# Two-layer transformer trunk with three gated attention branches and RMS norm

A Trainium2 kernel in Tile, and a series of changes to it. Each change is traced through the code, then its result is given.

The kernel keeps activations feature-major, 128 partitions by 512 tokens, and runs two layers of RMS norm, three attention branches, gating and an output projection, then a final norm. Each projection operand is split into a high and a low float32r part, and TensorE adds three products per term; its PSUM banks have the tags `mm`, `att` and `pv`, and VectorE and ScalarE evacuate them. The layers only fill a list `items`; a loop at the end walks it, tracing weight loads (`load`), splits (`split_to`) and each step's instructions. Half of the gate products go through `pair_steps`, which builds a two-by-two block product from seven half-size products. Every SBUF tile has a tag with a fixed number of slots; the framework's scheduler generates the semaphore waits and gives a slot to the next tile once every access of its holder is done.

## The inputs

The reference program's inputs, by name, type and shape:

~~~text
x: float32 [1, 512, 1024]
norm_g: float32 [2, 1024]
w_in: float32 [2, 1024, 6660]
b_forget: float32 [2, 4]
sinks: float32 [2, 6]
w_br_a: float32 [2, 256, 1024]
w_br_b: float32 [2, 384, 1024]
w_br_c: float32 [2, 384, 1024]
w_out: float32 [2, 1024, 1024]
final_norm_g: float32 [1024]
~~~

## The kernel

This version passes the check below. Parts that the changes do not touch are left out, as marked.

~~~python
from contextlib import ExitStack
import concourse.bass as bass
import concourse.tile as tile
from concourse import mybir
from concourse._compat import with_exitstack
F32 = mybir.dt.float32
F32R = mybir.dt.float32r
I32 = mybir.dt.int32
AF = mybir.ActivationFunctionType
ALU = mybir.AluOpType
P = 128
S = 512
D = 1024
L = 2
KT = 8
HD = 64
EPS = 1e-6
BIG = 1e30
COL = dict(qa=0, ka=256, va=512, fa=768, za=772, qb=1028, kb=1412, vb=1796, zb=2180,
           qc=2564, kc=2948, vc=3076, zc=3204, ga=3588, gb=4612, gc=5636)
NBR = (2, 3, 3)
CH = 520
URG = 200
LATE = (0, 1, 2, 3, 4, 5, 7, 6)
RING = 7
RINGH = 10
def _chunks():
    out = []
    for l in range(L):
        for k in range(KT):
            out.append((("v", l, k), 512))
        for j in range(4):
            out.append((("f", l, j), 520))
        cols = []
        for n, w in (("qa", 2), ("ka", 2), ("za", 2), ("qb", 3), ("kb", 3), ("zb", 3),
                     ("qc", 3), ("kc", 1), ("zc", 3), ("ga", 8), ("gb", 8), ("gc", 8)):
            cols += [COL[n] + P * i for i in range(w)]
        for c in cols:
            for h in range(2):
                out.append((("u", l, c, h), 512))
        for br in range(3):
            for i in range(8):
                out.append((("p", l, br, i), P * NBR[br]))
        for e in range(8):
            for h in range(2):
                out.append((("o", l, e, h), 512))
    return out
def _offsets():
    off, at = {}, 0
    for key, n in _chunks():
        off[key] = (at, n)
        at += P * n
    return off, at
@with_exitstack
def tile_trunk(ctx: ExitStack, tc: tile.TileContext, xT, wpk, gT, gfT, bfg, snk,
               mask_a, mask_b, mask_c, ident_d, upper_d, cos_d, sin_d, out):
    nc = tc.nc
    off, _ = _offsets()
    sb = ctx.enter_context(tc.tile_pool(name="sb", bufs=1))
    pp = ctx.enter_context(tc.tile_pool(name="pp", bufs=1, space=bass.MemoryType.PSUM))
    uid = [0]
    def T(shape, dt, tag, bufs=1):
        uid[0] += 1
        return sb.tile(shape, dt, tag=tag, name=f"{tag}_{uid[0]}", bufs=bufs)
    def PS(tag, bufs):
        uid[0] += 1
        return pp.tile([P, S], F32, tag=tag, name=f"{tag}_{uid[0]}", bufs=bufs)
    def mm_bank():
        return PS("mm", 3)
    def att_bank():
        return PS("att", 4)
    def pv_bank():
        return PS("pv", 1)
    def tmp():
        return T([P, S], F32, "tmp", 7)
    def y_slot(n, dt=F32R):
        return T([P, CH], dt, f"y{n}")[:, :S]
    def rd(ap):
        return ap.bitcast(F32)
    def const(src, shape, tag):
        t = T(shape, F32, tag)
        nc.sync.dma_start(t, src)
        return t
    g_sb = T([P, L, KT], F32, "g")
    nc.scalar.dma_start(g_sb, gT)
    x1d = tc.dram_tile([P, KT, S], F32, name="x1d")
    ones = T([P, 1], F32, "ones")
    nc.vector.memset(ones, 1.0)
    items = []
    def urgent(fn):
        def run():
            with tc.high_priority(URG):
                fn()
        return run
    def step(pe, chunks=()):
        items.append((list(chunks), pe))
    def do(*fns):
        for fn in fns:
            if fn is not None:
                items.append((None, fn))
    def mm3(ps, wh, wl, xh, xl, first, last, part=False):
        nc.tensor.matmul(ps, wh, xh, start=first, stop=False, skip_group_check=part)
        nc.tensor.matmul(ps, wh, xl, start=False, stop=False, skip_group_check=part)
        nc.tensor.matmul(ps, wl, xh, start=False, stop=last, skip_group_check=part)
    def unit(l, col):
        return [("u", l, col, h) for h in range(2)]
    def run_unit(HL, xh, xl, order=tuple(range(KT))):
        ps = mm_bank()
        for k in order:
            wh, wl = HL[k // 4]
            c = (k % 4) * P
            mm3(ps, wh[:, c:c + P], wl[:, c:c + P], xh[k], xl[k], k == order[0], k == order[-1])
        return ps
    XH, XL = [None] * KT, [None] * KT
    st = {}
    def split_x(x, l, k, parts=1):
# ... lines 117 to 120 left out
        for c in range(0, S, w):
            c = slice(c, c + w)
            nc.scalar.activation(XH[k][:, c], x[:, c], AF.Copy, scale=g)
        for c in range(0, S, w):
            c = slice(c, c + w)
            nc.vector.scalar_tensor_tensor(XL[k][:, c], x[:, c], g, rd(XH[k][:, c]),
                                           op0=ALU.mult, op1=ALU.subtract)
    def square_sum(x, k):
        if k == 0:
            st["acc"] = T([P, S], F32, "ys", 2)
            nc.scalar.activation(st["acc"], x, AF.Square)
        else:
            sq = tmp()
            nc.scalar.activation(sq, x, AF.Square)
            eng = nc.vector if k == KT - 1 else nc.gpsimd
            eng.tensor_tensor(st["acc"], st["acc"], sq, op=ALU.add)
    def rms_pe(_, tbs=range(4), accs=("acc",)):
        ps = st["ss"] = pv_bank()
        for n, tb in enumerate(tbs):
            for j, a in enumerate(accs):
                nc.tensor.matmul(ps[:, tb:tb + 1], st[a][:, n * P:(n + 1) * P], ones,
                                 start=j == 0, stop=j == len(accs) - 1)
    def rms_post(tbs=range(4)):
        c = slice(tbs[0], tbs[-1] + 1)
        v, t, vh = (T([P, 4], F32, n)[:, c] for n in ("rv", "rt", "rh"))
        seed = T([P, 4], I32, "r0")[:, c]
        st["r"] = T([P, 4], F32, "r")
        r = st["r"][:, c]
        nc.vector.tensor_scalar(v, st["ss"][:, c], 1.0 / D, EPS, op0=ALU.mult, op1=ALU.add)
        nc.vector.tensor_scalar(seed, v.bitcast(I32), -0.5, float(0x5F3759DF), op0=ALU.mult, op1=ALU.add)
        nc.vector.tensor_scalar(vh, v, -0.5, None, op0=ALU.mult)
        y = seed.bitcast(F32)
        for _ in range(3):
            nc.vector.tensor_tensor(t, y, y, op=ALU.mult)
            nc.vector.tensor_tensor(t, t, vh, op=ALU.mult)
            nc.vector.scalar_tensor_tensor(r, t, 1.5, y, op0=ALU.add, op1=ALU.mult)
            y = r
    def rms_root(tbs):
        c = slice(tbs[0], tbs[-1] + 1)
        v, t, y = (T([P, 4], F32, n)[:, c] for n in ("rv", "rt", "rh"))
        st["r"] = T([P, 4], F32, "r")
# ... lines 162 to 168 left out
    def root_warm():
        st["eps"] = T([P, 1], F32, "eps")
        nc.vector.memset(st["eps"], EPS)
        nc.scalar.activation(T([P, 1], F32, "warm"), ones, AF.Sqrt)
    def rbc_pe(_, tbs=range(4)):
        ps = st["rb"] = pv_bank()
        for n, tb in enumerate(tbs):
            nc.tensor.transpose(ps[:, n * P:(n + 1) * P],
                                st["r"][:, tb:tb + 1].to_broadcast([P, P]), st["ident"])
    def rbc_post():
        rbc = st["rbc"] = T([P, S], F32, "rbc")
        nc.scalar.copy(rbc, st["rb"])
    def v_item(l, k):
        def pe(HL):
            if k == 0:
                st["vb"] = [att_bank() for _ in range(4)]
            wh, wl = HL[0]
            for tb in range(4):
                xh, xl = XH[k][:, tb * P:(tb + 1) * P], XL[k][:, tb * P:(tb + 1) * P]
                ps = st["vb"][tb]
                nc.tensor.matmul(ps, xh, wh[:, :S], start=k == 0, stop=False)
                nc.tensor.matmul(ps, xh, wl[:, :S], start=False, stop=False)
                nc.tensor.matmul(ps, xl, wh[:, :S], start=False, stop=k == KT - 1)
        step(pe, [("v", l, k)])
    def vbc_evac():
        st["VB"] = []
        for tb in range(4):
            t = T([P, 8, P], F32R, f"vb{tb}")
            ps = st["vb"][tb].rearrange("p (h d) -> p h d", h=8)
            r = st["r"][:, tb:tb + 1]
            nc.scalar.activation(t[:, :, :HD], ps, AF.Copy, scale=r)
            nc.vector.scalar_tensor_tensor(t[:, :, HD:], ps, r, rd(t[:, :, :HD]),
                                           op0=ALU.mult, op1=ALU.subtract)
            st["VB"].append(t)
    def va_item(l):
        W = 260
# ... lines 205 to 215 left out
        def pe(HL):
            st["va"] = []
            for tb in range(4):
                ps = att_bank() if tb == 3 else mm_bank()
                one(HL, tb, ps)
                st["va"].append(ps)
        def post():
            st["VA"] = []
            f = st["f"] = T([P, 4, 4], F32, "f")
            for tb in range(4):
                t = T([P, 4, P], F32R, f"va{tb}")
                ps = st["va"][tb]
                p3 = ps[:, :256].rearrange("p (h d) -> p h d", h=4)
                r = st["r"][:, tb:tb + 1]
                nc.vector.scalar_tensor_tensor(f[:, tb, :], ps[:, 256:260], r,
                                               st["bf"][:, 4 * l:4 * l + 4],
                                               op0=ALU.mult, op1=ALU.add)
                nc.scalar.activation(t[:, :, :HD], p3, AF.Copy, scale=r)
                nc.vector.scalar_tensor_tensor(t[:, :, HD:], p3, r, rd(t[:, :, :HD]),
                                               op0=ALU.mult, op1=ALU.subtract)
                st["VA"].append(t)
            e = T([P, 4, 4], F32, "fe")
            nc.scalar.activation(e, f, AF.Abs)
            nc.scalar.activation(e, e, AF.Exp, scale=-1.0)
            nc.scalar.activation(e, e, AF.Ln, bias=1.0)
            lf = st["lf"] = T([P, 4, 4], F32, "lf")
            nc.vector.scalar_tensor_tensor(lf, f, 0.0, e, op0=ALU.min, op1=ALU.subtract)
# ... lines 243 to 254 left out
    def cum_post():
        c8 = T([P, 16], F32, "c8")
        ch = T([P, 16], F32R, "ch")
        cc = st["cc"] = T([P, 16, 2], F32, "cc")
        nc.vector.tensor_scalar(c8, st["cu"][:, 0:16], -8.0, None, op0=ALU.mult)
        nc.vector.tensor_copy(ch, c8)
        nc.vector.tensor_copy(cc[:, :, 0], rd(ch))
        nc.vector.tensor_tensor(cc[:, :, 1], c8, rd(ch), op=ALU.subtract)
    def crow_prep(p):
        cb = st["cb"] = T([P, 4, P], F32, "tmp", 7)
        cc = st["cc"].rearrange("p (b h) t -> p b h t", b=4)
        c4 = cb.rearrange("p b (w r) -> p b w r", w=4)
        for n, h in ((0, 2 * p + 1), (2, 2 * p)):
            nc.vector.tensor_copy(c4[:, :, n:n + 2, :],
                                  cc[:, :, h, :].unsqueeze(3).to_broadcast([P, 4, 2, 32]))
    def crow_item(p):
        def pe(_):
            ps = st["cr"] = mm_bank()
            for tb in range(4):
                nc.tensor.transpose(ps[:, tb * P:(tb + 1) * P], st["cb"][:, tb, :], st["ident"])
        def post():
            ps = st["cr"]
            nc.scalar.copy(st["K2", 2 * p][HD:, :], ps[HD:, :])
            nc.scalar.copy(st["K2", 2 * p + 1][:HD, :], ps[:HD, :])
        return pe, post
    def qk_tile():
        return T([P, S], F32R, "qk", 12)
    def plain(ps):
        t = tmp()
        nc.vector.tensor_tensor(t, ps, st["rbc"], op=ALU.mult)
        return t
    def rope_1(ps):
        x, sw, t = plain(ps), tmp(), tmp()
        for a, b in ((0, 32), (32, 0), (64, 96), (96, 64)):
            nc.sync.dma_start(sw[a:a + 32, :], x[b:b + 32, :])
        nc.gpsimd.tensor_tensor(t, x, st["cos"], op=ALU.mult)
        return t, sw
    def rope_2(t, sw):
        nc.vector.tensor_tensor(sw, sw, st["sin"], op=ALU.mult)
        nc.vector.tensor_tensor(t, t, sw, op=ALU.add)
# ... lines 295 to 315 left out
    def qk_item(l, kind, n, h):
# ... lines 317 to 319 left out
        def pe(HL):
            d["ps"] = run_unit(HL, XH, XL)
        def p1():
            if rope:
                d["t"], d["sw"] = rope_1(d["ps"])
            else:
                d["t"] = plain(d["ps"])
        def p2():
            fill(d["t"], h, True)
        def p3():
            rope_2(d["t"], d["sw"])
            fill(d["t"], h, False)
        return unit(l, COL[kind] + P * n), pe, p1, None if rope else p2, p3 if rope else None
    def z_item(l, kind, n, pair):
        d = {}
        def pe(HL):
            d["ps"] = run_unit(HL, XH, XL)
        def p1():
            zr = d["zr"] = tmp()
            nc.vector.scalar_tensor_tensor(zr, d["ps"], 0.25, st["rbc"], op0=ALU.mult, op1=ALU.mult)
            sz = st["sz", pair] = T([P, S], F32, "sz", 2)
            nc.scalar.activation(sz, zr, AF.Tanh, scale=2.0)
        def p2():
            sz = st["sz", pair]
            nc.vector.scalar_tensor_tensor(sz, sz, 1.0, d["zr"], op0=ALU.add, op1=ALU.mult)
        return unit(l, COL[kind] + P * n), pe, p1, p2, None
    NSB = (2, 2, 3, 4)
    def s_item(l, h):
# ... lines 348 to 355 left out
            def blk(ps, i, a, n):
                qs = slice(i * P, (i + 1) * P)
                nc.tensor.matmul(ps, q[:, qs], kh[:, a:a + n], start=True, stop=False)
                nc.tensor.matmul(ps, q2[:, qs], k2[:, a:a + n], start=False, stop=True)
# ... lines 360 to 375 left out
        def post():
            pt = st["P", h] = T([P, 1280], F32, "P", 2)
            ng = T([P, 4], F32, "ng", 2)
            den = T([P, 4], F32, "den", 2)
            at = 0
            blks = []
            for i in range(4):
                n = d["ps"][i].shape[-1]
                if band:
                    m = st["mc"][:, 256 - n:256]
                    init = st["nsnk"][:, l * 6 + h - 10:l * 6 + h - 9]
                else:
                    m = st["ma" if h < 4 else "mb"][:, 384 - P * i:512]
                    init = 3.0e38
                pb = pt[:, at:at + n]
                nc.vector.tensor_tensor_reduce(pb, d["ps"][i], m, -0.125, init, ALU.add, ALU.min,
                                               accum_out=ng[:, i:i + 1])
                nc.scalar.activation(pb, pb, AF.Exp, bias=ng[:, i:i + 1], scale=-1.0,
                                     accum_out=den[:, i:i + 1])
                blks.append(pb)
                at += n
            es = None
            if band:
                es = T([P, 4], F32, "es", 2)
                nc.scalar.activation(es, ng, AF.Exp, bias=st["snk"][:, l * 6 + h - 10:l * 6 + h - 9])
            d["x"] = (den, es, blks)
        def scale():
            den, es, blks = d["x"]
            if True:
                if band:
                    nc.vector.tensor_tensor(den, den, es, op=ALU.add)
                nc.vector.reciprocal(den, den)
                for i in range(4):
                    nc.vector.tensor_scalar(blks[i], blks[i], den[:, i:i + 1], None, op0=ALU.mult)
        return pe, post, scale
    def t_item(h):
        d = {}
        band = h >= 10
        def pe(_):
            pt = st["P", h]
            def tr(ps, c, src):
                nc.tensor.transpose(ps[:, c * P:(c + 1) * P], pt[:, src * P:(src + 1) * P], st["ident"])
            if band:
                b0, b1 = att_bank(), att_bank()
                diag = lambda i: 0 if i == 0 else 2 * i
                prev = lambda i: 2 * i - 1
                for c, s in enumerate((diag(3), diag(1), prev(2))):
                    tr(b0, c, s)
# ... lines 424 to 437 left out
        def post():
            for bk, n, o in d["bk"]:
                hh = st["PH"][:, o:o + n]
                nc.scalar.copy(hh, bk[:, :n])
                nc.vector.tensor_tensor(st["PL"][:, o:o + n], bk[:, :n], rd(hh), op=ALU.subtract)
        return pe, post
    def pv_item(l, h, pair):
# ... lines 445 to 458 left out
                for m, (j, o, q, n) in enumerate(plan):
                    nc.tensor.matmul(ps[:, q:q + n], v[j], src[:, o:o + n],
                                     start=w == 0 and m == 0, stop=w == 1 and m == 3)
        o = h % 2
        def copy():
            yl = d["yl"] = tmp()
            nc.scalar.copy(yl[:HD, :], d["ps"][HD:, :])
        def plus():
            if o == 0:
                st["ys"] = T([P, S], F32, "ys", 2)
            nc.vector.tensor_tensor(st["ys"][HD * o:HD * o + HD, :], d["ps"][:HD, :], d["yl"][:HD, :], op=ALU.add)
        def rest():
            ys = st["ys"]
            nc.vector.tensor_tensor(ys, ys, st["sz", pair], op=ALU.mult)
            if pair < 6:
                yh, yo = (y_slot((2 * pair + w) % 10) for w in range(2))
            else:
                yh, yo = (T([P, S], F32R, f"va{2 * pair - 12 + w}") for w in range(2))
            nc.scalar.copy(yh, ys)
            nc.vector.tensor_tensor(yo, ys, rd(yh), op=ALU.subtract)
            st["Y", pair] = (yh, yo)
        return pe, copy, plus, rest if o else None
    HT = S // 2
    T0, T1 = slice(0, HT), slice(HT, S)
    def sum_places(k):
        if k < 2:
            return tuple(T([P, 8, P], F32R, f"vb{2 * k + w}").rearrange("p h d -> p (h d)") for w in range(2))
        if k == 2:
            return st["PH"][:, P:P + 1024], st["PL"][:, P:P + 1024]
        return tuple(T([P, 1280], F32R, "P", 2)[:, :1024] for _ in range(2))
    def sums_load(l, *ks):
        def run():
            src = xT if l == 0 else x1d
            for k in ks:
                for kk in (k, k + 4):
                    t = st["xa", kk] = tmp()
                    nc.sync.dma_start(t, src[:, kk, :])
        return run
    def sums(l, k):
        def run():
            a, b = st["xa", k], st["xa", k + 4]
            for kk, t in ((k, a), (k + 4, b)):
                nc.scalar.activation(t, t, AF.Copy, scale=g_sb[:, l, kk:kk + 1])
            u, v = tmp(), tmp()
            nc.vector.tensor_tensor(u[:, T0], a[:, T1], b[:, T1], op=ALU.add)
            nc.vector.tensor_tensor(u[:, T1], u[:, T0], a[:, T0], op=ALU.subtract)
            nc.vector.tensor_tensor(v[:, T0], a[:, T0], a[:, T1], op=ALU.subtract)
            nc.vector.tensor_tensor(v[:, T1], b[:, T0], u[:, T1], op=ALU.subtract)
            h, lo = sum_places(k)
            for n, w in ((0, u), (1, v)):
                c = slice(n * S, n * S + S)
                nc.scalar.copy(h[:, c], w)
                nc.vector.tensor_tensor(lo[:, c], w, rd(h[:, c]), op=ALU.subtract)
            st["SH", k], st["SL", k] = h, lo
        return run
    def m_item(l, br, i):
        base = (0, 2, 5)[br]
        d = {}
        def pe(HL):
            d["g"] = run_unit(HL, XH, XL)
            ps = d["p"] = mm_bank()
            wh, wl = HL[2]
            n = NBR[br]
            for kk in range(n):
                yh, yo = st["Y", base + kk]
                mm3(ps, wh[:, kk * P:(kk + 1) * P], wl[:, kk * P:(kk + 1) * P], yh, yo,
                    kk == 0, kk == n - 1)
        def p1():
            gr = d["gr"] = tmp()
            nc.vector.tensor_tensor(gr, d["g"], st["rbc"], op=ALU.mult)
            nc.scalar.activation(gr, gr, AF.Tanh, scale=0.5)
        def p2():
            gr = d["gr"]
            if br == 0:
                m = st["M", i] = T([P, S], F32, "mg", 8)
                nc.vector.scalar_tensor_tensor(m, gr, 1.0, d["p"], op0=ALU.add, op1=ALU.mult)
                return
            m = st["M", i]
            nc.vector.scalar_tensor_tensor(gr, gr, 1.0, d["p"], op0=ALU.add, op1=ALU.mult)
            nc.vector.tensor_tensor(m, m, gr, op=ALU.add)
        return unit(l, COL["g" + "abc"[br]] + P * i) + [("p", l, br, i)], pe, p1, p2, None
    def pair_steps(l, br, i, last=False):
        base = (0, 2, 5)[br]
        n = NBR[br]
        d = {}
        now = urgent if br == 2 else (lambda fn: fn)
        def A(half, tok):
            return lambda k: (XH[k + 4 * half][:, tok], XL[k + 4 * half][:, tok])
        def Sm(m):
            c = slice((m - 1) * HT, m * HT)
            return lambda k: (st["SH", k][:, c], st["SL", k][:, c])
        def prod(bank, form, xf):
            def pe(HL):
                new = bank not in d
                if new:
                    d[bank] = att_bank()[:, :HT]
                wh, wl = HL[0]
                for k in range(4):
                    c = slice(k * P, (k + 1) * P)
                    xh, xl = xf(k)
                    mm3(d[bank], wh[:, c], wl[:, c], xh, xl, new and k == 0, k == 3,
                        bank != "c")
            step(pe, [("w", l, br, i, form)])
        def branch(u):
            def pe(HL):
                ps = d["p", u] = mm_bank()
                wh, wl = HL[0]
                for kk in range(n):
                    yh, yo = st["Y", base + kk]
                    mm3(ps, wh[:, kk * P:(kk + 1) * P], wl[:, kk * P:(kk + 1) * P], yh, yo,
                        kk == 0, kk == n - 1)
            step(pe, [("p", l, br, i + u)])
        def norm(u, c):
            def run():
                gr = d["g", u][:, c]
                nc.vector.tensor_tensor(gr, gr, st["rbc"][:, c], op=ALU.mult)
            return run
        def gate(u, c):
            def run():
                gr = d["g", u][:, c]
                nc.scalar.activation(gr, gr, AF.Tanh, scale=0.5)
            return run
        def merge(u, c):
            def run():
                gr = d["g", u][:, c]
                m = st["M", i + u][:, c]
                nc.vector.scalar_tensor_tensor(gr, gr, 1.0, d["p", u][:, c], op0=ALU.add, op1=ALU.mult)
                nc.vector.tensor_tensor(m, m, gr, op=ALU.add)
                if br < 2:
                    return
                if ("MH", i + u, l) not in d:
                    d["MH", i + u, l] = True
                    pair = []
                    for w in range(2):
                        q = 2 * (i + u) + w
                        pair.append(qk_tile() if q < 12 else y_slot(q - 8))
                    st["MH", i + u], st["ML", i + u] = pair
                mh, ml = st["MH", i + u][:, c], st["ML", i + u][:, c]
                nc.scalar.copy(mh, m)
                nc.vector.tensor_tensor(ml, m, rd(mh), op=ALU.subtract)
            return run
        def start():
            d["e"], d["e5"] = tmp(), tmp()
            d["g", 0], d["g", 1] = tmp(), tmp()
        def e1():
            start()
            nc.scalar.copy(d["e"][:, T0], d["a"])
        def c11():
            nc.vector.tensor_tensor(d["g", 0][:, T0], d["c"], d["e"][:, T0], op=ALU.add)
            norm(0, T0)()
        def e5():
            nc.scalar.copy(d["e5"][:, T0], d["b"])
        def e2():
            nc.scalar.copy(d["e"][:, T1], d["a"])
        def c12():
            nc.vector.tensor_tensor(d["g", 1][:, T0], d["b"], d["e"][:, T1], op=ALU.add)
        def c22():
            nc.vector.tensor_tensor(d["g", 1][:, T1], d["a"], d["e5"][:, T0], op=ALU.add)
            norm(1, slice(0, S))()
            gate(1, slice(0, S))()
        def c21():
            nc.vector.tensor_tensor(d["g", 0][:, T1], d["a"], st["rbc"][:, T1], op=ALU.mult)
            gate(0, T1 if last else slice(0, S))()
        prod("a", 0, A(0, T0))
        do(now(e1))
        prod("c", 1, A(1, T0))
        do(now(c11))
        prod("b", 2, Sm(1))
        do(now(e5))
        prod("a", 3, Sm(2))
        do(now(e2))
        branch(0)
        if last:
            do(now(gate(0, T0)), now(merge(0, T0)))
        prod("b", 4, Sm(4))
        do(now(c12))
        prod("a", 5, Sm(3))
        do(now(c22))
        branch(1)
        do(now(merge(1, slice(0, S))))
        prod("a", 6, A(1, T1))
        do(now(c21))
        do(now(merge(0, T1 if last else slice(0, S))))
    def load_res(e):
        t = st["xr", e] = T([P, S], F32, "sz", 2)
        nc.sync.dma_start(t, xT[:, e, :])
    def o_item(e):
        d = {}
        def pe(HL):
            if e == 0:
                load_res(0)
                load_res(1)
            d["ps"] = run_unit(HL, [st["MH", i] for i in range(8)], [st["ML", i] for i in range(8)], LATE)
        def post():
            x1 = tmp()
            nc.vector.tensor_tensor(x1, d["ps"], st["xr", e], op=ALU.add)
            if e + 2 < 8:
                load_res(e + 2)
            nc.sync.dma_start(x1d[:, e, :], x1)
            split_x(x1, 1, e)
            square_sum(x1, e)
        step(pe, [("o", 0, e, h) for h in range(2)])
        do(post)
    def load_half(n):
        hf, e = divmod(n, 8)
        t = st["xr", n] = T([P, S], F32, "sz", 2)[:, :HT]
        nc.sync.dma_start(t, x1d[:, e, hf * HT:(hf + 1) * HT])
    def last_item(hf, e):
        d = {}
        n = 8 * hf + e
        tok = slice(hf * HT, (hf + 1) * HT)
        def pe(HL):
            if n == 0:
                load_half(0)
                load_half(1)
            if hf == 0:
                st["WO", e] = HL
            ps = mm_bank()[:, :HT]
            for k in LATE:
                wh, wl = st["WO", e][k // 4]
                c = (k % 4) * P
                mm3(ps, wh[:, c:c + P], wl[:, c:c + P], st["MH", k][:, tok], st["ML", k][:, tok],
                    k == LATE[0], k == LATE[-1])
            d["ps"] = ps
        def post():
            if hf == 0:
                st["X2", e] = T([P, S], F32, "mg", 8)
            x2 = st["X2", e][:, tok]
            nc.vector.tensor_tensor(x2, d["ps"], st["xr", n], op=ALU.add)
            if n + 2 < 16:
                load_half(n + 2)
            acc = f"acc{hf}"
            if e == 0:
                st[acc] = T([P, S], F32, "ys", 2)[:, :HT]
                nc.scalar.activation(st[acc], x2, AF.Square)
            else:
                sq = tmp()[:, :HT]
                nc.scalar.activation(sq, x2, AF.Square)
                if e < KT - 1:
                    nc.vector.tensor_tensor(st[acc], st[acc], sq, op=ALU.add)
                else:
                    st[f"sq{hf}"] = sq
            nc.scalar.activation(x2, x2, AF.Copy, scale=st["gf"][:, e:e + 1])
        step(pe, [("o", L - 1, e, h) for h in range(2)] if hf == 0 else ())
        do(post)
    def store_half(hf):
        rbc = T([P, S], F32, "rbc")[:, :HT]
        nc.scalar.copy(rbc, st["rb"][:, :HT])
        for g in range(4):
            o = tmp()
            for j in range(2):
# ... lines 710 to 712 left out
                if e in (5, 7):
                    nc.gpsimd.tensor_tensor(ot, x2, rbc, op=ALU.mult)
                else:
                    nc.vector.tensor_tensor(ot, st["rb"][:, :HT], x2, op=ALU.mult)
            nc.sync.dma_start(out[:, hf, 2 * g:2 * g + 2, :], o.rearrange("p (e t) -> p e t", e=2))
    def last_projection():
# ... lines 719 to 723 left out
        for e in range(8):
            last_item(1, e)
            if e == 1:
                step(lambda _: rms_pe(_, h0, ("acc0", "sq0")))
                do(lambda: rms_root(h0))
            if e == 3:
                step(lambda _: rbc_pe(_, h0))
                do(lambda: store_half(0))
        step(lambda _: rms_pe(_, h1, ("acc1", "sq1")))
        do(lambda: rms_root(h1))
        step(lambda _: rbc_pe(_, h1))
        do(lambda: store_half(1))
    xs = [T([P, S], F32, "mg", 8) for _ in range(KT)]
    def solo(item):
        ch, pe, p1, p2, p3 = item
        step(pe, ch)
        do(p1, p2, p3)
    def layer(l):
        if l == 0:
            for k in range(KT):
                v_item(0, k)
        pe, post, ch = va_item(l)
# ... lines 746 to 751 left out
        def K(kind, n, h):
            return qk_item(l, kind, n, h)
        def Z(kind, n, pair):
            return z_item(l, kind, n, pair)
        def M(br, i):
            return m_item(l, br, i)
        qa = K("qa", 0, 0)
        step(qa[1], qa[0])
        step(cum_pe)
        do(cum_post, lambda: crow_prep(0), qa[2], qa[3])
        solo(K("ka", 0, 0))
        cr = crow_item(0)
        step(cr[0])
        do(cr[1])
        solo(Z("za", 0, 0))
        plan = {
            "b-1": [("qa", 1, 2)],
            "b0": [("ka", 1, 2)],
            "a1": [("za", 1, 1)],
            "b1": [("qb", 0, 4)],
            "a2": [("kb", 0, 4)],
            "b2": [("qb", 1, 6)],
            "a3": [("kb", 1, 6)],
            "b3": [("zb", 0, 2)],
            "a4": [("qb", 2, 8)],
            "b4": [("zb", 1, 3)],
            "a5": [("kb", 2, 8)],
            "b5": [(0, 0)],
            "a6": [(0, 1)],
            "b6": [("kc", 0, 100)],
            "a7": [("qc", 0, 10)],
            "b7": [(0, 2)],
            "a8": [("zb", 2, 4)],
            "b8": [("qc", 1, 12)],
            "a9": [("qc", 2, 14)],
            "b9": [(0, 3)],
            "a10": [(0, 4)],
            "b10": [("zc", 0, 5)],
            "a11": [(0, 5)],
            "b11": [],
            "a12": [(0, 6)],
            "b12": [],
            "a13": [("zc", 1, 6)],
            "b13": [],
            "a14": [("zc", 2, 7)],
            "b14": [],
            "a15": [(0, 7)],
            "b15": [],
            "a16": [(1, 0)],
            "b16": [(1, 1)],
        }
        def items_of(slot):
            out = []
            for p in plan[slot]:
                if len(p) == 2:
                    out.append(M(*p))
                else:
                    out.append((Z if p[0][0] == "z" else K)(*p))
            return out
        a3, b_prev, v_prev = [], [], None
        for h in range(17):
            A = items_of(f"a{h}") if h else []
            B = items_of(f"b{h}")
            if h:
                tpe, tpost = t_item(h - 1)
# ... lines 817 to 828 left out
            else:
                spe, spost, sscale = s_item(l, 0)
                step(spe)
                do(spost, sscale)
                solo(items_of("b-1")[0])
            if h < 15:
                spe, spost, sscale = s_item(l, h + 1)
# ... lines 836 to 849 left out
            a3 = [it[4] for it in A]
            if h == 0:
                do(lambda: crow_prep(1))
            for n, it in enumerate(B):
                step(it[1], it[0])
                if n + 1 < len(B):
                    do(it[2], it[3])
                    it = B[n] = it[:2] + (None, None) + it[4:]
            b_prev = B
            if h == 0:
                cr = crow_item(1)
                step(cr[0])
        for it in b_prev:
            do(it[2], it[3])
        do(sums(l, 0), sums_load(l, 1))
        solo(M(1, 2))
        do(sums(l, 1))
        solo(M(1, 3))
        for br, i in ((1, 4), (1, 6), (2, 0), (2, 2), (2, 4), (2, 6)):
            last = (br, i) == (2, 6)
            if l == 1 and last:
                do(lambda: ctx.enter_context(tc.manual_schedule()))
            pair_steps(l, br, i, last)
        if l + 1 < L:
            o_item(0)
            for e in range(1, 8):
                o_item(e)
                v_item(1, e - 1)
            v_item(1, 7)
        else:
            last_projection()
    for l in range(L):
        layer(l)
    seq = [c for it in items for c in it[0] or ()]
    where = {key: i for i, key in enumerate(seq)}
    raw, hl, busy = {}, {}, {}
    ptr = dict(load=0, split=0, used=0)
    LAST_O = ("o", L - 1)
    PAIRS = [k[2:4] for k in seq if k[0] == "w" and k[1] == 0 and k[4] == 0]
    def is_plain(key):
        return key[:2] in (("v", 0), ("f", 0), LAST_O)
    def block(key):
        o, w = off[key]
        return bass.AP(tensor=wpk.tensor, offset=wpk.offset + o, ap=[[w, P], [1, w]]), w
    def quarters(key):
        _, l, br, u, _ = key
        c = [COL["g" + "abc"[br]] + P * (u + w) for w in range(2)]
        return dict(B11=("u", l, c[0], 0), B12=("u", l, c[1], 0), B22=("u", l, c[1], 1), B21=("u", l, c[0], 1))
    def raw_slots(key):
        if key[0] == "w":
            n = PAIRS.index(key[2:4])
            if key[2:4] <= (2, 0):
                return ["qk"] * 4, ("p", key[1], 1, 0)
            return ([f"y{m}" for m in ((2, 3, 8, 9) if key[3] != 4 else (4, 5, 6, 7))],
                    ("p", key[1], 1, 7))
        if key[0] == "v":
            return [f"y{key[2]}"], None
        if key[0] == "f":
            return [f"y{(8 + key[2]) % 10}"], None
        n = (2 * key[2] + key[3]) % 8
        return [f"xh{n}" if n < 4 else f"xl{n - 4}"], ("w", key[1], 2, 6, 0)
    def free(tags, since):
        if since is not None and where[since] >= ptr["used"]:
            return False
        return all(t == "qk" or busy.get(t, -1) < ptr["split"] for t in tags)
    def places(key):
        n = 2 * key[2] + key[3] if key[:2] == LAST_O else 0
        h = T([P, CH], F32R, "wh", RINGH) if n < 10 else None
        if n < RING:
            return h, None
        if n < 10:
            return h, T([P, S], F32R, f"va{n - 7}")
        t = T([P, 2 * S], F32R, f"vb{n - 10}") if n < 14 else T([P, 1280], F32R, "P", 2)
        return t[:, :S], t[:, S:2 * S]
    def load(n):
        while ptr["load"] < min(n, len(seq)):
            i = ptr["load"]
            key = seq[i]
            if is_plain(key) or key[0] == "w" and key[4] == 0:
# ... lines 929 to 932 left out
                for tag, (name, k) in zip(tags, src.items()):
                    ap, w = block(k)
                    t = (T([P, S], F32, "qk", 12) if tag == "qk" else
                         T([P, CH if tag[0] == "y" else S], F32, tag))
                    raw[key[:4], name] = t
# ... lines 938 to 940 left out
            if not is_plain(key) and not (key[0] == "w" and key[4] in (2, 3, 5, 6)):
                k = key if key[0] != "w" else quarters(key)[{0: "B11", 1: "B21", 4: "B22"}[key[4]]]
                ap, w = block(k)
                nc.gpsimd.dma_start(hl[i][0][:, :w], ap)
            ptr["load"] += 1
    def source(key):
        if key[0] != "w":
            return raw.pop((key[:4], None))
        b11, b12, b21, b22 = (raw[key[:4], n][:, :S] for n in ("B11", "B12", "B21", "B22"))
        a, b, o = {2: (b12, b11, b11), 3: (b22, b11, b11), 5: (b22, b12, b12), 6: (b21, b11, b21)}[key[4]]
        nc.vector.tensor_tensor(o, a, b, op=ALU.subtract)
        return o
    def split_to(n):
        while ptr["split"] < min(n, ptr["load"]):
# ... lines 955 to 957 left out
            if lo is None:
                lo = T([P, CH], F32R, "wl", RING)
            hl[i] = (h, lo)
            if is_plain(key) or key[0] == "w" and key[4] in (2, 3, 5, 6):
                w = S if key[0] == "w" else off[key][1]
                r = source(key)
                (nc.vector.tensor_copy if i == 0 else nc.scalar.copy)(h[:, :w], r[:, :w])
                eng = nc.gpsimd if key[:2] == LAST_O and key[3] == 0 else nc.vector
                eng.tensor_tensor(lo[:, :w], r[:, :w], rd(h[:, :w]), op=ALU.subtract)
            else:
                k = key if key[0] != "w" else quarters(key)[{0: "B11", 1: "B21", 4: "B22"}[key[4]]]
                ap, w = block(k)
                nc.scalar.activation(lo[:, :w], rd(h[:, :w]), AF.Copy, scale=-1.0)
                nc.gpsimd.dma_start(lo[:, :w], ap, accum_op=ALU.add)
            ptr["split"] += 1
    warm = T([P, 1], F32, "warm")
    nc.scalar.activation(warm, ones, AF.Exp)
    cold = T([P, S], F32R, "qk", 12)
    nc.vector.memset(rd(cold), 0.0)
    ps = pv_bank()
    for _ in range(10):
        nc.tensor.matmul(ps, cold[:, :P], cold, start=True, stop=True)
    for k in range(KT):
        nc.sync.dma_start(xs[k], xT[:, k, :])
        load(min(k + 1, 5))
    split_x(xs[0], 0, 0, 2)
    split_to(1)
    split_x(xs[1], 0, 1)
    split_to(2)
    square_sum(xs[0], 0)
    nsnk = st["nsnk"] = T([P, 6 * L], F32, "nsnk")
    st["PH"] = T([P, 1408], F32R, "PH")
    st["PL"] = T([P, 1408], F32R, "PL")
    def load_consts():
        st["ident"] = const(ident_d, [P, P], "ident")
        st["cos"] = const(cos_d, [P, S], "cos")
        st["sin"] = const(sin_d, [P, S], "sin")
        st["upper"] = const(upper_d, [P, P], "upper")
        st["bf"] = const(bass.AP(tensor=bfg.tensor, offset=bfg.offset, ap=[[0, P], [1, 4 * L]]), [P, 4 * L], "bf")
        st["snk"] = const(bass.AP(tensor=snk.tensor, offset=snk.offset, ap=[[0, P], [1, 6 * L]]), [P, 6 * L], "snk")
        st["ma"] = const(mask_a, [P, S], "ma")
        st["mb"] = const(mask_b, [P, S], "mb")
        st["mc"] = const(mask_c, [P, 256], "mc")
        st["gf"] = const(gfT, [P, KT], "gf")
    pos = 0
    for n, (chunks, fn) in enumerate(items):
        if chunks is None:
            fn()
            continue
        end = pos + len(chunks)
        load(end)
        split_to(end)
        assert ptr["split"] >= end, seq[pos]
        fn([hl.pop(i) for i in range(pos, end)])
        ptr["used"] = end
        if n < KT - 1:
            if n + 2 < KT:
                split_x(xs[n + 2], 0, n + 2)
            square_sum(xs[n + 1], n + 1)
        if n == 4:
            load_consts()
            nc.vector.tensor_scalar(nsnk, st["snk"], -1.0, None, op0=ALU.mult)
            nc.gpsimd.memset(rd(st["PH"][:, :P]), 0.0)
            nc.gpsimd.memset(rd(st["PL"][:, :P]), 0.0)
        load(pos + RINGH if n > 4 else pos + 8)
        split_to(pos + RING)
        pos = end
def _consts():
# ... lines 1026 to 1035 left out
    ang = inv[:, None] * np.arange(S, dtype=f)[None, :]
    c, s = np.cos(ang), np.sin(ang)
    cos = np.concatenate([c, c, c, c]).astype(f)
    sin = np.concatenate([-s, s, -s, s]).astype(f)
    return dict(mask_a=ma, mask_b=mb, mask_c=mc, ident=np.eye(P, dtype=f),
                upper=np.triu(np.ones((P, P), f)), cos=cos, sin=sin)
def _pack(w_in, w_br, w_out):
    import numpy as np
    off, total = _offsets()
    flat = np.empty(total, w_in.dtype)
    def block(a):
        n, c = a.shape[0] // P, a.shape[1]
        return a.reshape(n, P, c).transpose(1, 0, 2).reshape(-1)
    for key, (o, n) in off.items():
        kind, l = key[:2]
        if kind == "v":
            r = slice(P * key[2], P * key[2] + P)
            a = np.concatenate([w_in[l, r, COL["vb"]:COL["vb"] + 384], w_in[l, r, COL["vc"]:COL["vc"] + 128]], 1)
        elif kind == "f":
# ... lines 1055 to 1063 left out
def kernel(x, norm_g, w_in, b_forget, sinks, w_br_a, w_br_b, w_br_c, w_out, final_norm_g):
# ... lines 1065 to 1070 left out
    arrays = dict(
        xT=x[0].T.reshape(KT, P, S).transpose(1, 0, 2),
        wpk=_pack(w_in, (w_br_a, w_br_b, w_br_c), w_out),
        gT=norm_g.reshape(L, KT, P).transpose(2, 0, 1),
# ... lines 1075 to 1081 left out
    for name, a in arrays.items():
        a = _np.ascontiguousarray(a)
        feed[f"in_{name}_dram"] = a
        args.append(nc.dram_tensor(f"in_{name}_dram", a.shape, mybir.dt.from_np(a.dtype), kind="ExternalInput").ap())
    args.append(nc.dram_tensor("out_0_dram", (P, 2, KT, S // 2), F32, kind="ExternalOutput").ap())
# ... lines 1087 to 1092 left out
~~~

## The check

Each version is built for the chip and then run in the instruction-level simulator with its race detector on. The run must end, and the outputs must be finite and agree with the reference within bounds. A version can fail by a data race (a PSUM bank conflict among them), a semaphore race, a deadlock, NaN or inf, wrong values, a read of memory that it has not written, or a refusal by the build. The simulator fills memory that was never written with NaN and refuses most reads of bytes that still belong to an earlier tile. Tile gives a tile its slot at its first write; tiles of one tag take their slots in the order in which the code first writes them, while other ready work may be reordered; a deadlock over slots is found when the kernel is built.

## Change 1, to the kernel above

~~~diff
--- before.py
+++ after.py
@@ -535,7 +535,17 @@
                 return
             m = st["M", i]
             nc.vector.scalar_tensor_tensor(gr, gr, 1.0, d["p"], op0=ALU.add, op1=ALU.mult)
+            if br == 1:
+                nc.gpsimd.tensor_tensor(m, m, gr, op=ALU.add)
+                return
             nc.vector.tensor_tensor(m, m, gr, op=ALU.add)
+            pair = []
+            for w in range(2):
+                n = 2 * i + w
+                pair.append(T([P, S], F32R, "qk", 12) if n < 12 else T([P, S], F32R, "y", 10))
+            nc.scalar.copy(pair[0], m)
+            nc.vector.tensor_tensor(pair[1], m, rd(pair[0]), op=ALU.subtract)
+            st["MH", i], st["ML", i] = pair
         return unit(l, COL["g" + "abc"[br]] + P * i) + [("p", l, br, i)], pe, p1, p2, None
     def pair_steps(l, br, i, last=False):
         base = (0, 2, 5)[br]
@@ -583,7 +593,7 @@
                 gr = d["g", u][:, c]
                 m = st["M", i + u][:, c]
                 nc.vector.scalar_tensor_tensor(gr, gr, 1.0, d["p", u][:, c], op0=ALU.add, op1=ALU.mult)
-                nc.vector.tensor_tensor(m, m, gr, op=ALU.add)
+                (nc.vector if last else nc.gpsimd).tensor_tensor(m, m, gr, op=ALU.add)
                 if br < 2:
                     return
                 if ("MH", i + u, l) not in d:
~~~

The branch-1 merge adds into `st["M", i]` move from VectorE to GpSimd, as do the `pair_steps` adds except in the last pair, and `m_item` gains a branch-2 tail splitting `m` into `qk` and `y` tiles. Two things are to be checked: whether the moved adds touch only SBUF and finish before `m` is read, and whether every tile `m_item` requests gets a slot within SBUF.

`m` is a tile of tag `mg` and `gr` a tile of tag `tmp`, both from pool `sb`, so each moved add reads and writes SBUF only. The PSUM operand, `d["p"]` or `d["p", u]`, is consumed before the add by `nc.vector.scalar_tensor_tensor`, which stays on VectorE. The Trainium skill's page "PSUM — Partial Sum Buffer" states that GpSimd cannot access PSUM; no moved instruction asks it to.

The scheduler sees `gr` written on VectorE and read on GpSimd, and `m` written on GpSimd and then read by `nc.scalar.copy(mh, m)` and the `ml` subtract, so it places waits on both sides. Those waits point backwards only: `load(end)` and `split_to(end)` trace a step's weights before its adds, and a prefetch by `load(pos + RINGH)` needs a `wh` slot last held by a chunk before `pos`.

`m_item` is built for `(0, 0)` to `(0, 7)` and `(1, 0)` to `(1, 3)`. Branch 0 returns early as before, and branch 1 returns after its GpSimd add, so `pair = []` is never reached. Tag `y` with 10 slots is never created and no extra `qk` tile is requested: the SBUF total is unchanged.

Verdict: it passes the check.

Result: the version passed the check.

## Change 2, to the kernel above

~~~diff
--- before.py
+++ after.py
@@ -541,7 +541,7 @@
         base = (0, 2, 5)[br]
         n = NBR[br]
         d = {}
-        now = urgent if br == 2 else (lambda fn: fn)
+        now = urgent
         def A(half, tok):
             return lambda k: (XH[k + 4 * half][:, tok], XL[k + 4 * half][:, tok])
         def Sm(m):
@@ -612,10 +612,14 @@
             nc.scalar.copy(d["e"][:, T1], d["a"])
         def c12():
             nc.vector.tensor_tensor(d["g", 1][:, T0], d["b"], d["e"][:, T1], op=ALU.add)
+            if last:
+                norm(1, T0)()
+                gate(1, T0)()
         def c22():
             nc.vector.tensor_tensor(d["g", 1][:, T1], d["a"], d["e5"][:, T0], op=ALU.add)
-            norm(1, slice(0, S))()
-            gate(1, slice(0, S))()
+            c = T1 if last else slice(0, S)
+            norm(1, c)()
+            gate(1, c)()
         def c21():
             nc.vector.tensor_tensor(d["g", 0][:, T1], d["a"], st["rbc"][:, T1], op=ALU.mult)
             gate(0, T1 if last else slice(0, S))()
@@ -674,11 +678,11 @@
             if hf == 0:
                 st["WO", e] = HL
             ps = mm_bank()[:, :HT]
-            for k in LATE:
+            for k in range(KT):
                 wh, wl = st["WO", e][k // 4]
                 c = (k % 4) * P
                 mm3(ps, wh[:, c:c + P], wl[:, c:c + P], st["MH", k][:, tok], st["ML", k][:, tok],
-                    k == LATE[0], k == LATE[-1])
+                    k == 0, k == KT - 1)
             d["ps"] = ps
         def post():
             if hf == 0:
~~~

Every pair's evacuations become urgent, the last pair normalises and gates the halves of `d["g", 1]` separately, and `last_item` accumulates in plain `k` order. Two things are to be checked: whether each half of `d["g", 1]` is normalised and gated exactly once before `merge(1, ...)` reads it, and whether the raised priority and new `k` order leave no cycle of waits over slots or engine queues.

In the last pair `c12` writes columns 0 to 255 of `d["g", 1]` and then runs `norm(1, T0)` and `gate(1, T0)`; `c22` writes columns 256 to 511 and runs both with `c = T1`. In the other pairs `c12` adds neither, and `c22` runs both once over `slice(0, S)`. `merge(1, slice(0, S))` is traced after `do(now(c22))` and `branch(1)`, so its read waits for both halves, each treated once.

`urgent` changes only the choice among ready instructions. No tile is added: a pair still has four `tmp` tiles against 7 slots, first written in the order `e`, `g0`, `e5`, `g1`, and every input was traced earlier. Priority therefore creates no wait that code order lacked.

In `last_item`, `range(KT)` starts the group at `k == 0` and stops it at `k == KT - 1`, the first and last of its 24 matmuls. `st["MH", 6]` gets its second half in the final `merge(0, T1)`, traced before any `last_item` and needing nothing from one. TensorE may wait there, but no circle forms.

Verdict: it passes the check.

Result: the version passed the check.

## Change 3, to the kernel above

~~~diff
--- before.py
+++ after.py
@@ -81,6 +81,9 @@
         t = T(shape, F32, tag)
         nc.sync.dma_start(t, src)
         return t
+    def load_turns():
+        st["cos"] = const(cos_d, [P, S], "cos")
+        st["sin"] = const(sin_d, [P, S], "sin")
     g_sb = T([P, L, KT], F32, "g")
     nc.scalar.dma_start(g_sb, gT)
     x1d = tc.dram_tile([P, KT, S], F32, name="x1d")
@@ -471,7 +474,7 @@
             ys = st["ys"]
             nc.vector.tensor_tensor(ys, ys, st["sz", pair], op=ALU.mult)
             if pair < 6:
-                yh, yo = (y_slot((2 * pair + w) % 10) for w in range(2))
+                yh, yo = (y_slot(2 * pair + w) if pair < 5 else T([P, S], F32R, ("cos", "sin")[w]) for w in range(2))
             else:
                 yh, yo = (T([P, S], F32R, f"va{2 * pair - 12 + w}") for w in range(2))
             nc.scalar.copy(yh, ys)
@@ -541,7 +544,7 @@
         base = (0, 2, 5)[br]
         n = NBR[br]
         d = {}
-        now = urgent if br == 2 else (lambda fn: fn)
+        now = urgent
         def A(half, tok):
             return lambda k: (XH[k + 4 * half][:, tok], XL[k + 4 * half][:, tok])
         def Sm(m):
@@ -674,11 +677,11 @@
             if hf == 0:
                 st["WO", e] = HL
             ps = mm_bank()[:, :HT]
-            for k in LATE:
+            for k in range(KT):
                 wh, wl = st["WO", e][k // 4]
                 c = (k % 4) * P
                 mm3(ps, wh[:, c:c + P], wl[:, c:c + P], st["MH", k][:, tok], st["ML", k][:, tok],
-                    k == LATE[0], k == LATE[-1])
+                    k == 0, k == KT - 1)
             d["ps"] = ps
         def post():
             if hf == 0:
@@ -776,29 +779,29 @@
             "a4": [("qb", 2, 8)],
             "b4": [("zb", 1, 3)],
             "a5": [("kb", 2, 8)],
-            "b5": [(0, 0)],
-            "a6": [(0, 1)],
+            "b5": [],
+            "a6": [(0, 0)],
             "b6": [("kc", 0, 100)],
             "a7": [("qc", 0, 10)],
-            "b7": [(0, 2)],
+            "b7": [],
             "a8": [("zb", 2, 4)],
-            "b8": [("qc", 1, 12)],
-            "a9": [("qc", 2, 14)],
-            "b9": [(0, 3)],
-            "a10": [(0, 4)],
-            "b10": [("zc", 0, 5)],
-            "a11": [(0, 5)],
+            "b8": [],
+            "a9": [("qc", 1, 12)],
+            "b9": [("qc", 2, 14)],
+            "a10": [(0, 1)],
+            "b10": [],
+            "a11": [("zc", 0, 5)],
             "b11": [],
-            "a12": [(0, 6)],
+            "a12": [(0, 2)],
             "b12": [],
             "a13": [("zc", 1, 6)],
             "b13": [],
-            "a14": [("zc", 2, 7)],
+            "a14": [(0, 3)],
             "b14": [],
-            "a15": [(0, 7)],
+            "a15": [("zc", 2, 7)],
             "b15": [],
-            "a16": [(1, 0)],
-            "b16": [(1, 1)],
+            "a16": [(0, 4)],
+            "b16": [(0, 5)],
         }
         def items_of(slot):
             out = []
@@ -862,16 +865,17 @@
         for it in b_prev:
             do(it[2], it[3])
         do(sums(l, 0), sums_load(l, 1))
-        solo(M(1, 2))
+        solo(M(0, 6))
         do(sums(l, 1))
-        solo(M(1, 3))
-        for br, i in ((1, 4), (1, 6), (2, 0), (2, 2), (2, 4), (2, 6)):
+        solo(M(0, 7))
+        for br, i in ((1, 0), (1, 2), (1, 4), (1, 6), (2, 0), (2, 2), (2, 4), (2, 6)):
             last = (br, i) == (2, 6)
             if l == 1 and last:
                 do(lambda: ctx.enter_context(tc.manual_schedule()))
             pair_steps(l, br, i, last)
         if l + 1 < L:
             o_item(0)
+            do(load_turns)
             for e in range(1, 8):
                 o_item(e)
                 v_item(1, e - 1)
@@ -899,7 +903,7 @@
         if key[0] == "w":
             n = PAIRS.index(key[2:4])
             if key[2:4] <= (2, 0):
-                return ["qk"] * 4, ("p", key[1], 1, 0)
+                return ["qk"] * 4, ("p", key[1], 0, 4)
             return ([f"y{m}" for m in ((2, 3, 8, 9) if key[3] != 4 else (4, 5, 6, 7))],
                     ("p", key[1], 1, 7))
         if key[0] == "v":
@@ -990,8 +994,7 @@
     st["PL"] = T([P, 1408], F32R, "PL")
     def load_consts():
         st["ident"] = const(ident_d, [P, P], "ident")
-        st["cos"] = const(cos_d, [P, S], "cos")
-        st["sin"] = const(sin_d, [P, S], "sin")
+        load_turns()
         st["upper"] = const(upper_d, [P, P], "upper")
         st["bf"] = const(bass.AP(tensor=bfg.tensor, offset=bfg.offset, ap=[[0, P], [1, 4 * L]]), [P, 4 * L], "bf")
         st["snk"] = const(bass.AP(tensor=snk.tensor, offset=snk.offset, ap=[[0, P], [1, 6 * L]]), [P, 6 * L], "snk")
~~~

Pair 5 takes the `cos` and `sin` slots, `load_turns` reloads the tables between layers, branch-0 items move later, and all branch-1 items go through `pair_steps`. Two things are to be checked: whether every `rope_1` and `rope_2` call finds the tables in `st["cos"]` and `st["sin"]`, and whether the new `raw_slots` guard lets `qk` tiles be reused without a wait cycle.

`load_turns` runs in `load_consts`, before any `qk_item` step is traced, and again after `o_item(0)` in layer 0; each call rebinds `st["cos"]` and `st["sin"]`. Layer 0's last q or k unit, `("qc", 2, 14)`, is traced at `h` = 9, while pair 5 needs `t_item(11)` at `h` = 12, so for its slot pair 5's copy waits only for earlier ropes. The reload waits for pair 5's last readers, the `branch(1)` matmuls of pair `(2, 6)`, traced before it and independent of layer 1. Layer 1's ropes then read the new tiles, and `if l + 1 < L` allows no third load.

Pairs `(1, 0)` to `(2, 0)` each put four raw blocks in `qk`. Their guard, `("p", l, 0, 4)`, belongs to `a16`, and nine chunks lie between it and `("w", l, 1, 0, 0)`, so `free` can turn true in time. All Q and K tiles are requested by then, and `s_item(15)` was traced at `h` = 14.

Pair `(2, 0)` holds 4 raw and 4 `MH`/`ML` tiles, 8 of 12. Later raw blocks use `y` tags, and `MH`/`ML` grow to exactly 12. No wait points forward.

Verdict: it passes the check.

Result: the version passed the check.

## Change 4, on top of change 3

~~~diff
--- before.py
+++ after.py
@@ -615,10 +615,14 @@
             nc.scalar.copy(d["e"][:, T1], d["a"])
         def c12():
             nc.vector.tensor_tensor(d["g", 1][:, T0], d["b"], d["e"][:, T1], op=ALU.add)
+            if last:
+                norm(1, T0)()
+                gate(1, T0)()
         def c22():
             nc.vector.tensor_tensor(d["g", 1][:, T1], d["a"], d["e5"][:, T0], op=ALU.add)
-            norm(1, slice(0, S))()
-            gate(1, slice(0, S))()
+            c = T1 if last else slice(0, S)
+            norm(1, c)()
+            gate(1, c)()
         def c21():
             nc.vector.tensor_tensor(d["g", 0][:, T1], d["a"], st["rbc"][:, T1], op=ALU.mult)
             gate(0, T1 if last else slice(0, S))()
@@ -638,7 +642,10 @@
         prod("a", 5, Sm(3))
         do(now(c22))
         branch(1)
-        do(now(merge(1, slice(0, S))))
+        if last:
+            do(now(merge(1, T0)), now(merge(1, T1)))
+        else:
+            do(now(merge(1, slice(0, S))))
         prod("a", 6, A(1, T1))
         do(now(c21))
         do(now(merge(0, T1 if last else slice(0, S))))
@@ -875,7 +882,6 @@
             pair_steps(l, br, i, last)
         if l + 1 < L:
             o_item(0)
-            do(load_turns)
             for e in range(1, 8):
                 o_item(e)
                 v_item(1, e - 1)
@@ -994,7 +1000,8 @@
     st["PL"] = T([P, 1408], F32R, "PL")
     def load_consts():
         st["ident"] = const(ident_d, [P, P], "ident")
-        load_turns()
+        st["cos"] = const(cos_d, [P, S], "cos")
+        st["sin"] = const(sin_d, [P, S], "sin")
         st["upper"] = const(upper_d, [P, P], "upper")
         st["bf"] = const(bass.AP(tensor=bfg.tensor, offset=bfg.offset, ap=[[0, P], [1, 4 * L]]), [P, 4 * L], "bf")
         st["snk"] = const(bass.AP(tensor=snk.tensor, offset=snk.offset, ap=[[0, P], [1, 6 * L]]), [P, 6 * L], "snk")
~~~

The last pair's second unit is normalised, gated and merged in token halves, and the tables are loaded only in `load_consts`, without the reload between layers. Two things are to be checked: whether each half of `d["g", 1]` is normalised and gated once before its `merge`, and whether `st["cos"]` and `st["sin"]` hold the tables at every rope read in both layers.

With `last` set, `c12` writes `T0` of `d["g", 1]` and runs `norm(1, T0)` and `gate(1, T0)`; `c22` writes `T1` and runs both with `c = T1`. The two `merge` calls follow `branch(1)`. The first creates the `MH`/`ML` pair under `("MH", i + u, l)`, and the second finds that key and fills the other columns. Each half is treated once, so this place holds.

`load_turns` is still defined, but nothing calls it; `load_consts` makes the only `cos` and `sin` tables, one slot each. Layer 1 queues the same q and k units as layer 0, so `rope_1` there reads the original `cos` tile, which cannot be released before that.

`rest` still sends pair 5 to tag `cos`. In layer 0 `nc.scalar.copy(yh, ys)` needs the one slot and waits for layer 1's `rope_1`. That needs `XH` of layer 1, written from `o_item`'s `x1`; `o_item` needs every `st["MH", i]`; branch 2's `merge` needs `d["p", u]`; and `branch` builds that from `st["Y", 5]`, whose `yh` is the waiting tile. The circle is closed, and the build cannot order it.

Verdict: it deadlocks.

Result: the version deadlocked.

~~~text
DeadlockException: Deadlock detected!
Tile cos_519_2514 (needed by I-2516, InstTensorCopy from kernel.py::480) is waiting for a slot of tag 'cos' of pool 'sb' (bufs=1); all of that tag's slots are held by cos_74_278.
Tile sz_907_4591 (needed by I-4592, InstDMACopy from kernel.py::654) is waiting for a slot of tag 'sz' of pool 'sb' (bufs=2); all of that tag's slots are held by sz_901_4555, sz_902_4557.
Tile tmp_845_4206 (needed by I-4315, InstTensorTensor from kernel.py::622) is waiting for a slot of tag 'tmp' of pool 'sb' (bufs=7); all of that tag's slots are held by tmp_774_3831, tmp_775_3832, tmp_809_4018, tmp_810_4019, tmp_842_4203, tmp_843_4204, tmp_844_4205.
[cut]
~~~

## Change 5, on top of change 3

~~~diff
--- before.py
+++ after.py
@@ -615,10 +615,14 @@
             nc.scalar.copy(d["e"][:, T1], d["a"])
         def c12():
             nc.vector.tensor_tensor(d["g", 1][:, T0], d["b"], d["e"][:, T1], op=ALU.add)
+            if last:
+                norm(1, T0)()
+                gate(1, T0)()
         def c22():
             nc.vector.tensor_tensor(d["g", 1][:, T1], d["a"], d["e5"][:, T0], op=ALU.add)
-            norm(1, slice(0, S))()
-            gate(1, slice(0, S))()
+            c = T1 if last else slice(0, S)
+            norm(1, c)()
+            gate(1, c)()
         def c21():
             nc.vector.tensor_tensor(d["g", 0][:, T1], d["a"], st["rbc"][:, T1], op=ALU.mult)
             gate(0, T1 if last else slice(0, S))()
@@ -638,7 +642,10 @@
         prod("a", 5, Sm(3))
         do(now(c22))
         branch(1)
-        do(now(merge(1, slice(0, S))))
+        if last:
+            do(now(merge(1, T0)), now(merge(1, T1)))
+        else:
+            do(now(merge(1, slice(0, S))))
         prod("a", 6, A(1, T1))
         do(now(c21))
         do(now(merge(0, T1 if last else slice(0, S))))
~~~

In the last pair the second unit's norm, gate and merge run per token half, the first half starting in `c12`. Two things are to be checked: whether each half of `d["g", 1]` is normalised and gated exactly once before its `merge` reads it, and whether both merges fill one `MH`/`ML` pair, in an order that `tc.manual_schedule` can run without a wait cycle.

With `last` set, `c12` adds into columns 0 to 255 of `d["g", 1]` and runs `norm(1, T0)` and `gate(1, T0)`. `c22` adds into columns 256 to 511, sets `c = T1` and runs both on that half. Both functions are traced before `branch(1)`, and `merge(1, T0)` and `merge(1, T1)` after it, so each merge reads a half that was scaled by `rbc` once and passed through Tanh once.

The first merge finds `("MH", 7, l)` absent from `d`, takes `y6` and `y7` for `q` = 14 and 15, and records the key; the second writes the other columns of the same tiles. These tags last held raw blocks of pair `(2, 4)`, consumed by that pair's splits. Pair `(2, 6)` keeps its raw blocks in `y2`, `y3`, `y8` and `y9`.

Code order alone suffices under `tc.manual_schedule`: each merge needs `d["p", 1]`, the gates and `st["M", 7]`, all traced earlier. `prod("a", 6, ...)`, `c21` and `merge(0, T1)` come later and feed neither. The pair occupies two of three `mm` banks and four of seven `tmp` slots, so no wait points forward.

Verdict: it passes the check.

Result: the version passed the check.

## Change 6, on top of change 5

~~~diff
--- before.py
+++ after.py
@@ -22,8 +22,8 @@
 CH = 520
 URG = 200
 LATE = (0, 1, 2, 3, 4, 5, 7, 6)
-RING = 7
-RINGH = 10
+RING = 6
+RINGH = 8
 def _chunks():
     out = []
     for l in range(L):
@@ -81,9 +81,6 @@
         t = T(shape, F32, tag)
         nc.sync.dma_start(t, src)
         return t
-    def load_turns():
-        st["cos"] = const(cos_d, [P, S], "cos")
-        st["sin"] = const(sin_d, [P, S], "sin")
     g_sb = T([P, L, KT], F32, "g")
     nc.scalar.dma_start(g_sb, gT)
     x1d = tc.dram_tile([P, KT, S], F32, name="x1d")
@@ -474,7 +471,7 @@
             ys = st["ys"]
             nc.vector.tensor_tensor(ys, ys, st["sz", pair], op=ALU.mult)
             if pair < 6:
-                yh, yo = (y_slot(2 * pair + w) if pair < 5 else T([P, S], F32R, ("cos", "sin")[w]) for w in range(2))
+                yh, yo = (y_slot(2 * pair + w) for w in range(2))
             else:
                 yh, yo = (T([P, S], F32R, f"va{2 * pair - 12 + w}") for w in range(2))
             nc.scalar.copy(yh, ys)
@@ -544,7 +541,7 @@
         base = (0, 2, 5)[br]
         n = NBR[br]
         d = {}
-        now = urgent
+        now = urgent if br == 2 else (lambda fn: fn)
         def A(half, tok):
             return lambda k: (XH[k + 4 * half][:, tok], XL[k + 4 * half][:, tok])
         def Sm(m):
@@ -684,11 +681,11 @@
             if hf == 0:
                 st["WO", e] = HL
             ps = mm_bank()[:, :HT]
-            for k in range(KT):
+            for k in LATE:
                 wh, wl = st["WO", e][k // 4]
                 c = (k % 4) * P
                 mm3(ps, wh[:, c:c + P], wl[:, c:c + P], st["MH", k][:, tok], st["ML", k][:, tok],
-                    k == 0, k == KT - 1)
+                    k == LATE[0], k == LATE[-1])
             d["ps"] = ps
         def post():
             if hf == 0:
@@ -794,11 +791,11 @@
             "a8": [("zb", 2, 4)],
             "b8": [],
             "a9": [("qc", 1, 12)],
-            "b9": [("qc", 2, 14)],
+            "b9": [],
             "a10": [(0, 1)],
             "b10": [],
             "a11": [("zc", 0, 5)],
-            "b11": [],
+            "b11": [("qc", 2, 14)],
             "a12": [(0, 2)],
             "b12": [],
             "a13": [("zc", 1, 6)],
@@ -882,7 +879,6 @@
             pair_steps(l, br, i, last)
         if l + 1 < L:
             o_item(0)
-            do(load_turns)
             for e in range(1, 8):
                 o_item(e)
                 v_item(1, e - 1)
@@ -1001,7 +997,8 @@
     st["PL"] = T([P, 1408], F32R, "PL")
     def load_consts():
         st["ident"] = const(ident_d, [P, P], "ident")
-        load_turns()
+        st["cos"] = const(cos_d, [P, S], "cos")
+        st["sin"] = const(sin_d, [P, S], "sin")
         st["upper"] = const(upper_d, [P, P], "upper")
         st["bf"] = const(bass.AP(tensor=bfg.tensor, offset=bfg.offset, ap=[[0, P], [1, 4 * L]]), [P, 4 * L], "bf")
         st["snk"] = const(bass.AP(tensor=snk.tensor, offset=snk.offset, ap=[[0, P], [1, 6 * L]]), [P, 6 * L], "snk")
~~~

Pair 5 gets slots `y10` and `y11`, the table reload, plain `k` order and wider urgency are reverted, a `qc` item moves later, and the rings become `RING = 6`, `RINGH = 8`. Two things are to be checked: whether the total of all tags fits in SBUF, and whether `places` gives each tile in `st["WO", e]` a slot that lasts until `last_item(1, e)`.

`y10` and `y11` are new tags of `[P, CH]` float32r, 2080 bytes each per partition. With `RING = 6`, chunk `n` = 6 also falls through to `f"va{n - 7}"`, which names a new tag `va-1` of 2048 bytes. Against these 6208 bytes, `wh` loses two slots and `wl` one, 6240 bytes. The total is 32 bytes below the version it starts from, so space holds.

`places` takes a `wh` tile for every `n < 10`, and `last_item(0, e)` keeps the tiles in `st["WO", e]` for `last_item(1, e)`. Chunks 0 to 7, the weights of `e` = 0 to 3, fill all eight slots. Chunk 8 of `last_item(0, 4)` needs a ninth when `split_to` copies into `h`.

The first reader that can free a slot is `last_item(1, 0)`. It stands behind `last_item(0, 4)` in code, and `mm` tiles are first written in code order. Item 4's matmuls wait for chunk 8, chunk 8 for a slot, the slot for item 8, and item 8 for item 4. `load_half(4)`, issued after item 2's residual add, is stuck behind two held `sz` slots as well.

Verdict: it deadlocks.

Result: the version deadlocked.

~~~text
DeadlockException: Deadlock detected!
Tile wh_1821_9328 (needed by I-9377, InstTensorCopy from kernel.py::971) is waiting for a slot of tag 'wh' of pool 'sb' (bufs=8); all of that tag's slots are held by wh_1782_9117, wh_1785_9136, wh_1789_9154, wh_1794_9179, wh_1797_9200, wh_1801_9219, wh_1806_9247, wh_1813_9289.
Tile sz_1835_9383 (needed by I-9384, InstDMACopy from kernel.py::672) is waiting for a slot of tag 'sz' of pool 'sb' (bufs=2); all of that tag's slots are held by sz_1817_9296, sz_1827_9340.
If the tiles on a line above must be live at the same time, raise bufs= for their tag or give some of them another tag.
  line 1094, in kernel: with _tile.TileContext(nc) as tc:
~~~
